# A change to a kernel

A Trainium2 kernel in Tile. Each change is traced through the code before it is run; then its result is given, and at the end why.

## The inputs

From the reference program:

~~~python
D_MODEL = 2048
BATCH = 1
SEQ = 256
DEPTH = 1
CHUNK = 64
Q_BLOCK = 128
PLE_DIM = 256
EPS = 1e-6
DN_HEADS = 8
DN_HEAD_DIM = 128
DN_WIDTH = DN_HEADS * DN_HEAD_DIM
CONV_K = 4
MLA_HEADS = 8
MLA_NOPE = 128
MLA_ROPE = 64
MLA_V = 128
KV_RANK = 512
MLA_WIDTH = MLA_HEADS * MLA_V
ROPE_BASE = 10000.0
D_FF = 4 * D_MODEL
IN_SIZES = (DN_WIDTH, DN_WIDTH, DN_WIDTH, DN_WIDTH, DN_HEADS, DN_HEADS,
            MLA_HEADS * (MLA_NOPE + MLA_ROPE), KV_RANK, MLA_ROPE, D_MODEL, D_MODEL)
D_IN = sum(IN_SIZES)
kernel_name = "hybrid_gdn_mla_parallel_block"
_drawn_inputs = setup_inputs
def setup_inputs(seed: int = 0) -> dict:
    key = jax.random.key(seed)
    ks = iter(jax.random.split(key, 40))
    f32 = jnp.float32
    def nrm(shape, fan_in):
        return jax.random.normal(next(ks), shape, f32) * (fan_in ** -0.5)
    def gain(n):
        return 1.0 + 0.02 * jax.random.normal(next(ks), (DEPTH, n), f32)
    x = jax.random.normal(next(ks), (BATCH, SEQ, D_MODEL), f32)
    p = jax.random.normal(next(ks), (DEPTH, BATCH, SEQ, PLE_DIM), f32)
    offset = jax.random.randint(next(ks), (BATCH,), 0, 4096, dtype=jnp.int32)
    positions = offset[:, None] + jnp.arange(SEQ, dtype=jnp.int32)[None, :]
    dt = jnp.exp(jax.random.uniform(next(ks), (DEPTH, DN_HEADS), f32,
                                    minval=math.log(1e-3), maxval=math.log(0.1)))
    dt_bias = dt + jnp.log(-jnp.expm1(-dt))
    a_log = jnp.log(jax.random.uniform(next(ks), (DEPTH, DN_HEADS), f32, minval=1.0, maxval=16.0))
    return {
        "x": x,
        "p": p,
        "positions": positions,
        "mix_norm": gain(D_MODEL),
        "w_in": nrm((DEPTH, D_MODEL, D_IN), D_MODEL),
        "conv_w": nrm((DEPTH, CONV_K, 3 * DN_WIDTH), CONV_K),
        "dt_bias": dt_bias,
        "a_log": a_log,
        "dn_out_norm": gain(DN_HEAD_DIM),
        "ckv_norm": gain(KV_RANK),
        "w_kv_up": nrm((DEPTH, KV_RANK, MLA_HEADS * (MLA_NOPE + MLA_V)), KV_RANK),
        "q_nope_norm": gain(MLA_NOPE),
        "q_rope_norm": gain(MLA_ROPE),
        "k_nope_norm": gain(MLA_NOPE),
        "k_rope_norm": gain(MLA_ROPE),
        "w_branch_a": nrm((DEPTH, DN_WIDTH, D_MODEL), DN_WIDTH),
        "w_branch_b": nrm((DEPTH, MLA_WIDTH, D_MODEL), MLA_WIDTH),
        "w_out": nrm((DEPTH, D_MODEL, D_MODEL), D_MODEL),
        "mlp_norm": gain(D_MODEL),
        "w_mlp_up": nrm((DEPTH, D_MODEL, D_FF), D_MODEL),
        "w_mlp_down": nrm((DEPTH, D_FF, D_MODEL), D_FF),
        "ple_norm": gain(D_MODEL),
        "w_ple_gate": nrm((DEPTH, D_MODEL, D_MODEL), D_MODEL),
        "w_ple": nrm((DEPTH, PLE_DIM, D_MODEL), PLE_DIM),
    }
def setup_inputs(seed=0):
    import zlib
    import numpy as np
    out = dict(_drawn_inputs(seed))
    spreads = {}
    factors = {'mix_norm': 4.806,
     'dn_out_norm': 21.584,
     'ckv_norm': 31.628,
     'q_nope_norm': 30.144,
     'q_rope_norm': 49.169,
     'k_nope_norm': 30.826,
     'k_rope_norm': 45.279,
     'mlp_norm': 13.577,
     'ple_norm': 200.0,
     'w_ple_gate': 23.128,
     'p': 8.0,
     'w_ple': 8.0}
    for name, (base, spread) in spreads.items():
        noise = np.random.default_rng([zlib.crc32(name.encode()), seed]).standard_normal(out[name].shape)
        drawn = base * np.exp(spread * noise) if base else spread * noise
        out[name] = __import__('jax').numpy.asarray(drawn.astype(out[name].dtype))
    for name, factor in factors.items():
        out[name] = (out[name] * factor).astype(out[name].dtype)
    return out
~~~

## The kernel

This version passes the check below. Parts that the changes do not touch are left out, as marked.

~~~python
from contextlib import ExitStack
import numpy as np
import concourse.bass as bass
import concourse.tile as tile
from concourse import mybir
from concourse._compat import with_exitstack
F32 = mybir.dt.float32
F32R = mybir.dt.float32r
I32 = mybir.dt.int32
AF = mybir.ActivationFunctionType
ALU = mybir.AluOpType
AX = mybir.AxisListType
PSUM = bass.MemoryType.PSUM
P = 128
T = 256
NT = 2
D = 2048
KD = D // P
EPS = 1e-6
# ... lines 20 to 25 left out
C_K = 1024
C_V = 2048
C_Z = 3072
C_B = 4096
C_MQ = 4112
C_CKV = 5648
C_KR = 6160
C_GA = 6224
C_GB = 8272
LEVELS = (1, 2, 4, 8, 16, 32, 64)
NPIECE = 5
# ... lines 37 to 39 left out
def _constants():
    i = np.arange(P)
    row, col = i[:, None], i[None, :]
    cols, at, n = [], {}, 0
    def put(name, a):
        nonlocal n
        a = np.broadcast_to(np.asarray(a, np.float32), (P, a.shape[-1]))
        at[name] = (n, n + a.shape[-1])
        n += a.shape[-1]
        cols.append(a)
    put("ident", np.eye(P))
    put("c_mid", ((row >= 64) & (row <= col)) * 1.0 - ((col < row) & (row < 64)) * 1.0)
    put("c_from", (row <= col) * 1.0)
    put("c_to", (row > col) * 1.0)
    put("cap", np.where(col >= row, 0.0, -BIG))
    put("blk", np.where((row < 64) & (col >= 64), -BIG, 0.0))
# ... lines 56 to 61 stand in the diff
    pieces, left = [], 1.0 / (2.0 * np.pi)
    for _ in range(NPIECE):
        c = float(_round12(left))
        pieces.append(c)
        left -= c
    put("turn", np.array(pieces)[None])
    return np.ascontiguousarray(np.concatenate(cols, axis=1), np.float32), at
CST, AT = _constants()
@with_exitstack
def hybrid_block(ctx: ExitStack, tc: tile.TileContext, a, dbg=None):
# ... lines 72 to 74 left out
    w_in = a["w_in"][0]
    cpool = ctx.enter_context(tc.tile_pool(name="cpool", bufs=1))
    wpool = ctx.enter_context(tc.tile_pool(name="wpool", bufs=1))
    lpool = ctx.enter_context(tc.tile_pool(name="lpool", bufs=1))
# ... lines 79 to 111 stand in the diff
        nc.gpsimd.dma_start(grow[r0 : r0 + n, :], a[name][0].rearrange("(r p) -> r p", p=P))
# ... lines 113 to 119 stand in the diff
    nc.gpsimd.dma_start(hw[:, 0:8], a["a_log"][0].partition_broadcast(P))
    nc.gpsimd.dma_start(hw[:, 8:16], a["dt_bias"][0].partition_broadcast(P))
    nc.gpsimd.dma_start(rg[:, 0, :], a["q_rope_norm"][0].partition_broadcast(P))
    nc.gpsimd.dma_start(rg[:, 1, :], a["k_rope_norm"][0].partition_broadcast(P))
    posi = cpool.tile([P, NT], I32, name="posi")
    with nc.allow_non_contiguous_dma(reason="256 positions"):
# ... lines 126 to 136 stand in the diff
    def rsqrt(src, n, mul, add, name, post=None):
        v = small(n, f"{name}v")
        nc.vector.tensor_scalar(v, src, float(mul), float(add), ALU.mult, ALU.add)
        h = small(n, f"{name}h", I32)
        nc.vector.tensor_scalar(h, v.bitcast(I32), 1, None, ALU.logical_shift_right)
        y = small(n, f"{name}y")
        nc.vector.tensor_scalar(y.bitcast(I32), h, -1.0, float(0x5F3759DF), ALU.mult, ALU.add)
        for it in range(3):
            u = small(n, f"{name}u")
            nc.vector.scalar_tensor_tensor(u, y, -0.5, y, ALU.mult, ALU.mult)
            nc.vector.tensor_tensor(u, u, v, ALU.mult)
            y2 = small(n, f"{name}y")
            nc.vector.scalar_tensor_tensor(y2, u, 1.5, y, ALU.add, ALU.mult)
            y = y2
        if post is not None:
            y2 = small(n, f"{name}y")
            nc.vector.tensor_scalar(y2, y, float(post), None, ALU.mult)
            y = y2
        return y
    def split(hi, lo, src, scale=None):
        if scale is None:
            nc.scalar.copy(hi, src)
            nc.vector.tensor_tensor(lo, src, hi.bitcast(F32), ALU.subtract)
# ... lines 160 to 166 stand in the diff
                for tb in range(NT):
                    nc.tensor.transpose(
                        tp[:, k * T + tb * P : k * T + (tb + 1) * P],
                        src[:, tb, (2 * j + k) * P : (2 * j + k + 1) * P],
                        ident,
                    )
            if scales is None:
                split(hi[:, 2 * j : 2 * j + 2, :].rearrange("p a b -> p (a b)"),
                      lo[:, 2 * j : 2 * j + 2, :].rearrange("p a b -> p (a b)"), tp)
            else:
# ... lines 177 to 190 stand in the diff
            self.tiles[n] = (hi, lo)
# ... lines 192 to 215 stand in the diff
        def load(i):
            g, k = steps[i]
            t = wpool.tile([P, 2, 512], F32, tag="raw", name=f"raw{i}", bufs=RAW_BUFS)
# ... lines 219 to 226 left out
        def cut(i):
            g, k = steps[i]
            t = raws.pop(i)[:, :, : g.n]
            hi = wpool.tile([P, 2, 512], F32R, tag="whi", name=f"whi{i}", bufs=SPLIT_BUFS)
            lo = wpool.tile([P, 2, 512], F32R, tag="wlo", name=f"wlo{i}", bufs=SPLIT_BUFS)
            split(hi[:, :, : g.n], lo[:, :, : g.n], t)
            parts[i] = (hi, lo)
# ... lines 234 to 245 stand in the diff
                if g.before:
                    g.before()
                ps = [psA.tile([P, 512], F32, tag="mm", name=f"ps{i}_{tb}") for tb in range(NT)]
# ... lines 249 to 254 stand in the diff
                        nc.tensor.matmul(
# ... lines 256 to 264 stand in the diff
    def total_rsqrt(ss, name):
        tot = small(NT, f"{name}t")
        nc.vector.tensor_reduce(tot, ss, AX.X, ALU.add)
# ... lines 268 to 285 stand in the diff
        posf = small(NT, "posf")
        nc.vector.tensor_copy(posf, posi)
        ang = small(64, "ang")
        for tb in range(NT):
            nc.vector.tensor_scalar(ang[:, tb * 32 : (tb + 1) * 32], C("inv"),
                                    posf[:, tb : tb + 1], None, ALU.mult)
        yield
        a1 = small(64, "ang1", F32R)
# ... lines 294 to 300 stand in the diff
                C("turn").unsqueeze(2).to_broadcast([P, NPIECE, 64]), ALU.mult)
# ... lines 302 to 308 stand in the diff
        f = small(64, "turnf")
        nc.vector.tensor_reduce(f, prod.rearrange("p a b c -> p c (a b)"), AX.X, ALU.add)
        for i, off in enumerate((0.25, 0.0)):
            g_ = small(64, "turng")
# ... lines 313 to 320 left out
    def rope(dst, src, tb, nh, name):
# ... lines 322 to 330 left out
        t4 = mid(f"rt4{name}", shape=(P, nh, 32), tag="ropet", bufs=4)
        nc.vector.tensor_tensor(t3, x2, cos, ALU.mult)
        nc.vector.tensor_tensor(t4, x1, sin, ALU.mult)
        nc.vector.tensor_tensor(dst[:, :, 32:64], t3, t4, ALU.add)
# ... lines 335 to 353 stand in the diff
            nc.vector.tensor_scalar(ab[:, tb, :], ps[tb][:, 0:16], rxc[tb], None, ALU.mult)
            nc.vector.tensor_scalar(kr[:, tb, :], ps[tb][:, 16:80], rxc[tb], None, ALU.mult)
        def work():
            yield from rotary_tables()
            ss = small(NT, "krs")
            for tb in range(NT):
                squares_n(kr[:, tb, :], ss[:, tb : tb + 1], ROPE, f"kr{tb}")
            r = rsqrt(ss, NT, 1.0 / ROPE, EPS, "rkr")
            yield
            kd = mid("krd", shape=(P, NT, ROPE), tag="krd", bufs=1)
            for tb in range(NT):
                nc.vector.scalar_tensor_tensor(kr[:, tb, :], kr[:, tb, :], r[:, tb : tb + 1],
                                               rg[:, 1, :], ALU.mult, ALU.mult)
                rope(kd[:, tb, :].unsqueeze(1), kr[:, tb, :].unsqueeze(1), tb, 1, f"k{tb}")
            yield
            tp = bank("tp_kr")
# ... lines 370 to 378 stand in the diff
    def evac_mq(g, ps):
        q = big(f"mq{g}", shape=(P, NT, 2, QW))
        for tb in range(NT):
            nc.scalar.activation(q[:, tb].rearrange("p a b -> p (a b)"), ps[tb], AF.Copy, scale=rxc[tb])
        def work():
            ss = small(8, "mqs")
# ... lines 385 to 403 left out
            for tb in range(NT):
                for e in range(2):
                    nc.tensor.transpose(tn[:, e * T + tb * P : e * T + (tb + 1) * P], q[:, tb, e, 0:HD], ident)
                    nc.tensor.transpose(tr[:ROPE, e * T + tb * P : e * T + (tb + 1) * P], rot[:, tb, e, :], ident)
            mla["qn"][g] = mid(f"qnT{g}")
            nc.scalar.activation(mla["qn"][g], tn, AF.Copy, scale=gain("q_nope_norm"))
# ... lines 410 to 417 stand in the diff
        mla["v"][g] = v
        ss = small(4, "kns")
        for tb in range(NT):
# ... lines 421 to 423 left out
        def work():
            for tb in range(NT):
                for e in range(2):
                    squares_n(kn[:, tb, e, :], ss[:, 2 * tb + e : 2 * tb + e + 1], HD, f"kn{g}{tb}{e}")
            r = rsqrt(ss, 4, 1.0 / HD, EPS, "rkn")
            yield
            nc.vector.tensor_tensor(kn.rearrange("p a b c -> p (a b) c"), kn.rearrange("p a b c -> p (a b) c"),
                                    r.unsqueeze(2).to_broadcast([P, 4, HD]), ALU.mult)
            tn = bank(f"tp_kn{g}")
            for tb in range(NT):
                for e in range(2):
                    nc.tensor.transpose(tn[:, e * T + tb * P : e * T + (tb + 1) * P], kn[:, tb, e, :], ident)
# ... lines 436 to 448 stand in the diff
            for e in range(2):
# ... lines 450 to 489 stand in the diff
    gmid = cpool.tile([P, NT, NH], F32, name="gmid")
    efrom = cpool.tile([P, NT, NH], F32, name="efrom")
    eto = cpool.tile([P, NT, NH], F32, name="eto")
    def gates():
# ... lines 494 to 498 left out
        nc.vector.tensor_scalar(t[:, 0], t[:, 0], 1.0, None, ALU.add)
        nc.vector.reciprocal(beta, t[:, 0])
# ... lines 501 to 508 stand in the diff
        nc.vector.tensor_tensor(s, e, d, ALU.mult)
        nc.vector.tensor_tensor(z, s, s, ALU.mult)
# ... lines 511 to 519 left out
        ps = bank("gsum")[:, : 6 * NH].rearrange("p (b m h) -> p b m h", b=NT, m=3)
        for tb in range(NT):
# ... lines 522 to 527 left out
    gdn = [dict() for _ in range(2)]
    def evac_conv(kind, half, ps):
# ... lines 530 to 536 stand in the diff
            tp = bank(f"tp_cv{kind}{half}{pair}").rearrange("p (h t) -> p h t", h=2)
            for e in range(2):
# ... lines 539 to 541 left out
            for e in range(2):
                h = 2 * pair + e
                ct = "qkv".index(kind) * 8 + half * 4 + h
                w = lambda s: convw[:, (3 - s) * 24 + ct : (3 - s) * 24 + ct + 1]
                nc.scalar.activation(acc[:, h, :], tp[:, e, :], AF.Copy, scale=w(0))
# ... lines 547 to 554 stand in the diff
        if kind == "q":
            g["qT"] = act
# ... lines 557 to 562 stand in the diff
                    nc.tensor.matmul(ps[:, tb * 4 + h : tb * 4 + h + 1], sq[:, h, tb * P : (tb + 1) * P], ones,
                                     start=True, stop=True)
            r = rsqrt(ps[:, 0:8], 8, 1.0, EPS, f"l2{kind}", post=HD**-0.5 if kind == "q" else None)
            rk = mid(f"r{kind}{half}", shape=(P, NT, 4), tag=f"r{kind}", bufs=2)
# ... lines 567 to 569 left out
        if kind in "kv":
            tm = big(f"tm{kind}{half}", shape=(P, NT, 4, HD))
            for tb in range(NT):
                tp = bank(f"tp_tm{kind}{half}{tb}")
                for h in range(4):
                    nc.tensor.transpose(tp[:, h * P : (h + 1) * P], act[:, h, tb * P : (tb + 1) * P], ident)
                if kind == "v":
                    nc.scalar.copy(tm[:, tb].rearrange("p a b -> p (a b)"), tp)
                else:
                    nc.vector.tensor_tensor(tm[:, tb], tp.rearrange("p (h d) -> p h d", h=4),
                                            rk[:, tb].unsqueeze(2).to_broadcast([P, 4, HD]), ALU.mult)
# ... lines 581 to 587 stand in the diff
                    for tb in range(NT):
                        nc.tensor.transpose(tp[:, e * T + tb * P : e * T + (tb + 1) * P],
                                            tm[:, tb, 2 * pair + e, :], ident)
                nc.scalar.copy(kT[:, 2 * pair : 2 * pair + 2, :].rearrange("p a b -> p (a b)"), tp)
# ... lines 592 to 597 left out
    v4 = lambda t: t.rearrange("p (h d) -> p h d", h=4)
    def inverse(half, tb):
        g = gdn[half]
        kT, qT = g["kT"], g["qT"]
        ts = slice(tb * P, (tb + 1) * P)
        ps = bank(f"gr{half}{tb}")
# ... lines 604 to 608 left out
        for h in range(4):
            c = half * 4 + h
            hs = slice(h * P, (h + 1) * P)
# ... lines 612 to 616 left out
        for pair in range(2):
# ... lines 618 to 622 left out
            for e in range(2):
                h = 2 * pair + e
                c = half * 4 + h
                hs = slice(h * P, (h + 1) * P)
# ... lines 627 to 631 left out
        lv = lambda b: C(f"lv{b}").unsqueeze(1).to_broadcast([P, 4, P])
        idb = ident.unsqueeze(1).to_broadcast([P, 4, P])
        def masked(b):
# ... lines 635 to 685 stand in the diff
        g = gdn[half]
        kT, qT, k, v = g["kT"], g["qT"], g["k"], g["v"]
        o = big(f"o{half}", shape=(P, NT, 512))
        o_tm[half] = o
        state = None
        for tb in range(NT):
# ... lines 692 to 704 left out
            for h in range(4):
                hs = slice(h * P, (h + 1) * P)
                nc.tensor.matmul(ps[:, hs], g["inv_t", tb][:, hs], r[:, hs], start=True, stop=True)
# ... lines 708 to 710 left out
            rq = g["rq"][:, tb]
# ... lines 712 to 722 left out
            for h in range(4):
                hs = slice(h * P, (h + 1) * P)
# ... lines 725 to 729 left out
            if tb == 0:
                kd = mid(f"kd{half}")
                nc.vector.tensor_tensor(v4(kd), k[:, 0], per_head(heads(eto, 0, half)), ALU.mult)
                ps = bank(f"st{half}")
                for h in range(4):
                    hs = slice(h * P, (h + 1) * P)
                    nc.tensor.matmul(ps[:, hs], kd[:, hs], vn[:, hs], start=True, stop=True)
# ... lines 737 to 749 stand in the diff
            for h in range(4):
                squares_n(o[:, tb, h * P : (h + 1) * P], ss[:, 4 * tb + h : 4 * tb + h + 1], HD, f"o{half}{tb}{h}")
            yield
        r = rsqrt(ss, 8, 1.0 / HD, EPS, "ro")
        yield
        for tb in range(NT):
# ... lines 756 to 765 stand in the diff
        for tb in range(NT):
            nc.scalar.activation(s[:, tb, :], ps[tb], AF.Sigmoid, scale=rxc[tb])
        store[n] = s
    def evac_bb(n, ps):
        for tb in range(NT):
            nc.vector.tensor_tensor(yb[n][:, tb, :], ps[tb], yb[n][:, tb, :], ALU.mult)
    def evac_ba(n, ps):
# ... lines 773 to 792 stand in the diff
            nc.vector.tensor_copy(r1, total_rsqrt(ss1, "r1"))
# ... lines 794 to 848 stand in the diff
    r2c = [r2[:, tb : tb + 1] for tb in range(NT)]
    def evac_down(c, n, ps):
# ... lines 851 to 856 left out
    pT = Acts("pT", 2, per=2)
    pw = [None] * 4
    def load_p():
        t = wide("pt", shape=(P, NT, T))
        nc.sync.dma_start(t, a["p"][0][0].rearrange("(b p) d -> p b d", p=P))
        hi, lo = pT.alloc(0, wide)
        tp = bank("tp_p")
        for k in range(2):
# ... lines 865 to 870 stand in the diff
            nc.scalar.copy(t[:, tb, :], ps[tb])
        pw[n] = t
    def evac_ple(n, ps):
        s = wide(f"sg{n}", shape=(P, NT, 512))
        for tb in range(NT):
# ... lines 876 to 879 left out
    def up(c):
        for n in range(4):
            before = enter_mlp if c == 0 and n == 0 else None
# ... lines 883 to 918 left out
~~~

## The check

Each version is built for the chip and then run in the instruction-level simulator with its race detector on. The run must end, and the outputs must be finite and agree with the reference within bounds. A version can fail by a data race, a semaphore race, a deadlock, NaN or inf, wrong values, a read of memory that it has not written, or a refusal by the build. The simulator fills memory that was never written with NaN and refuses most reads of bytes that still belong to an earlier tile. Tile gives a tile its slot at its first write; tiles of one tag take their slots in the order in which the code first writes them, while other ready work may be reordered; a deadlock over slots is found when the kernel is built. The race detector takes semaphore waits and drains, with what follows from them, as order. Queue order serves between TensorE's matmuls and transposes, except in the row-tile case below; on another engine it does not order a compute instruction's write after an earlier compute instruction's read, whatever the distance. It also counts as data races, when nothing orders them, two engines on one PSUM bank and 32-partition quadrant, reads included; two matmuls from different row tiles of one tiling mode into one bank and quadrant; and two Pool instructions in which different Q7 cores both read or both write the same 16 partitions, the cores being counted from each operand's start partition. A wait on an engine's compute instruction covers its earlier compute instructions. Most reads of SBUF or PSUM bytes last written under another tensor's name are refused, padding included.

## Change 1, to the kernel above

~~~diff
--- before.py
+++ after.py
@@ -56,6 +56,11 @@
     for b in LEVELS:
         same = row // (2 * b) == col // (2 * b)
         put(f"lv{b}", same * ((row // b) % 2 == 0) * ((col // b) % 2 == 1) * 1.0)
+    for b in LEVELS[1:-1]:
+        put(f"bd{b}", (row // (2 * b) == col // (2 * b)) * 1.0)
+    for b in LEVELS[:-1]:
+        put(f"one{b}", ((row // b) % 2 == 0) * 1.0 * np.ones((1, 1)))
+        put(f"two{b}", ((row // b) % 2 == 1) * 1.0 * np.ones((1, 1)))
     half = ROPE // 2
     e = (-np.arange(half, dtype=np.float32) / np.float32(half)).astype(np.float64)
     put("inv", np.power(10000.0, e).astype(np.float32)[None])
@@ -79,33 +84,35 @@
     tiny = ctx.enter_context(tc.tile_pool(name="tiny", bufs=2))
     psA = ctx.enter_context(tc.tile_pool(name="psA", bufs=4, space=PSUM))
     psB = ctx.enter_context(tc.tile_pool(name="psB", bufs=4, space=PSUM))
-    RAW_BUFS, SPLIT_BUFS, BIG_BUFS = 6, 3, 22
+    RAW_BUFS, SPLIT_BUFS, AHEAD, BIG_BUFS = 5, 4, 3, 23
     def big(name, dt=F32, shape=(P, 1024)):
         return lpool.tile(list(shape), dt, tag="b4", name=name, bufs=BIG_BUFS)
     def bank(name):
         return psB.tile([P, 512], F32, tag="ms", name=name)
     def small(n, name, dt=F32):
-        return tiny.tile([P, n], dt, tag=f"t{name}", name=name)
+        return tiny.tile([P, n], dt, tag=f"t{name}", name=name, bufs=1 if n == 64 else 2)
     def dump(name, ap):
         if name in dbg:
             nc.sync.dma_start(dbg[name], ap)
-    xs = []
-    for n in range(4):
+    def load_x(n, eng):
         t = big(f"x{n}", shape=(P, NT, 512))
-        nc.sync.dma_start(t, x[:, n * 512 : (n + 1) * 512].rearrange("(b p) d -> p b d", p=P))
-        xs.append(t)
+        eng.dma_start(t, x[:, n * 512 : (n + 1) * 512].rearrange("(b p) d -> p b d", p=P))
+        return t
     cst = cpool.tile([P, CST.shape[1]], F32, name="cst")
     nc.scalar.dma_start(cst[:, :P], a["cst"][:, :P])
+    gmix = big("gmix", shape=(KD, P))
+    nc.scalar.dma_start(gmix, a["mix_norm"][0].rearrange("(r p) -> r p", p=P))
+    x_in = [load_x(n, nc.scalar) for n in range(4)]
     nc.gpsimd.dma_start(cst[:, P:], a["cst"][:, P:])
     def C(name):
         lo, hi = AT[name]
         return cst[:, lo:hi]
     ident = C("ident")
-    rows = (("mix_norm", 16), ("mlp_norm", 16), ("ple_norm", 16), ("ckv_norm", 4),
+    rows = (("mlp_norm", 16), ("ple_norm", 16), ("ckv_norm", 4),
             ("dn_out_norm", 1), ("q_nope_norm", 1), ("k_nope_norm", 1))
     nrows = sum(n for _, n in rows)
-    grow = cpool.tile([nrows, P], F32, name="grow")
-    crow = cpool.tile([96, P], F32, name="crow")
+    rowt = big("rowt", shape=(P, 2, P))
+    grow, crow = rowt[:nrows, 0, :], rowt[:96, 1, :]
     gcol = {}
     r0 = 0
     for name, n in rows:
@@ -113,7 +120,8 @@
         gcol[name] = r0
         r0 += n
     nc.gpsimd.dma_start(crow, a["conv_w"][0].rearrange("k (c p) -> (k c) p", p=P))
-    gains = cpool.tile([P, nrows], F32, name="gains")
+    gains = cpool.tile([P, nrows + KD], F32, name="gains")
+    gcol["mix_norm"] = nrows
     convw = cpool.tile([P, 96], F32, name="convw")
     hw = cpool.tile([P, 16], F32, name="hw")
     rg = cpool.tile([P, 2, ROPE], F32, name="rg")
@@ -126,11 +134,16 @@
         nc.gpsimd.dma_start(posi, a["positions"][0].rearrange("(b p) -> p b", p=P))
     ones = cpool.tile([P, 1], F32, name="ones")
     nc.vector.memset(ones, 1.0)
-    tp = bank("tp_gain")
-    nc.tensor.transpose(tp[:, :nrows], grow, ident[:nrows, :nrows])
-    nc.tensor.transpose(tp[:, 64:160], crow, ident[:96, :96])
-    nc.vector.tensor_copy(gains, tp[:, :nrows])
-    nc.vector.tensor_copy(convw, tp[:, 64:160])
+    tp = bank("tp_mix")
+    nc.tensor.transpose(tp[:, :KD], gmix, ident[:KD, :KD])
+    nc.vector.tensor_copy(gains[:, nrows:], tp[:, :KD])
+    def gain_columns():
+        tp = bank("tp_gain")
+        nc.tensor.transpose(tp[:, :nrows], grow, ident[:nrows, :nrows])
+        nc.tensor.transpose(tp[:, 64:160], crow, ident[:96, :96])
+        nc.vector.tensor_copy(gains[:, :nrows], tp[:, :nrows])
+        nc.vector.tensor_copy(convw, tp[:, 64:160])
+        yield
     def gain(name, k=0):
         c = gcol[name] + k
         return gains[:, c : c + 1]
@@ -160,7 +173,7 @@
         else:
             nc.scalar.activation(hi, src, AF.Copy, scale=scale)
             nc.vector.scalar_tensor_tensor(lo, src, scale, hi.bitcast(F32), ALU.mult, ALU.subtract)
-    def to_feature_major(src, hi, lo, name, scales=None):
+    def to_feature_major(src, hi, lo, name, scales=None, done=None, k0=0):
         for j in range(src.shape[2] // (2 * P)):
             tp = bank(f"tp_{name}{j}")
             for k in range(2):
@@ -177,14 +190,17 @@
                 for k in range(2):
                     split(hi[:, 2 * j + k, :], lo[:, 2 * j + k, :], tp[:, k * T : (k + 1) * T],
                           scales[2 * j + k])
-            yield
-    def run(g):
-        for _ in g:
-            pass
+            if done is not None:
+                done.ready.update((k0 + 2 * j, k0 + 2 * j + 1))
+            yield
     class Acts:
         def __init__(self, name, nk, per=4):
             self.name, self.per = name, per
             self.tiles = [None] * (nk // per)
+            self.ready = set()
+        def fill(self, n, src, scales=None, pool=None):
+            hi, lo = self.alloc(n, pool)
+            return to_feature_major(src, hi, lo, f"{self.name}{n}", scales, self, n * self.per)
         def alloc(self, n, pool=None):
             hi = (pool or big)(f"{self.name}h{n}", F32R, (P, self.per, T))
             lo = (pool or big)(f"{self.name}l{n}", F32R, (P, self.per, T))
@@ -192,24 +208,38 @@
             return hi, lo
         def at(self, k, part, tb):
             return self.tiles[k // self.per][part][:, k % self.per, tb * P : (tb + 1) * P]
-    side = []
-    def weave(n):
-        for _ in range(n):
-            while side:
+    class Lane:
+        def __init__(self):
+            self.work, self.last, self.gap = [], -9, 2
+        def add(self, *gens):
+            self.work.extend(gens)
+        def step(self):
+            while self.work:
                 try:
-                    next(side[0])
-                    break
+                    return next(self.work[0]) is not False
                 except StopIteration:
-                    side.pop(0)
-            else:
-                return
-    def drain():
-        while side:
-            weave(1)
+                    self.work.pop(0)
+            return False
+    lanes = [Lane() for _ in range(4)]
+    L_MLA, L_CONV, L_SOLVE, L_TURN = lanes
+    clock = [0, 0]
+    def weave(force=False):
+        clock[0] += 1
+        for i in range(len(lanes)):
+            n = (clock[1] + i) % len(lanes)
+            if (force or clock[0] - lanes[n].last >= lanes[n].gap) and lanes[n].step():
+                lanes[n].last = clock[0]
+                clock[1] = n + 1
+                return True
+        return False
+    def until(cond):
+        while not cond():
+            if not weave(True):
+                raise RuntimeError("side work cannot go on")
     class Group:
-        def __init__(self, acts, w, c0, n, nk, evac, weave=0, before=None, w2=None):
+        def __init__(self, acts, w, c0, n, nk, evac, before=None, w2=None):
             self.acts, self.w, self.c0, self.n, self.nk = acts, w, c0, n, nk
-            self.evac, self.weave, self.before, self.w2 = evac, weave, before, w2
+            self.evac, self.before, self.w2 = evac, before, w2
     def stream(groups):
         steps = [(g, k) for g in groups for k in range(0, g.nk, 2)]
         raws, parts = {}, {}
@@ -234,12 +264,12 @@
         n = len(steps)
         for i in range(min(RAW_BUFS, n)):
             load(i)
-        for i in range(min(2, n)):
+        for i in range(min(AHEAD, n)):
             cut(i)
         ps = None
         for i, (g, k0) in enumerate(steps):
-            if i + 2 < n:
-                cut(i + 2)
+            if i + AHEAD < n:
+                cut(i + AHEAD)
             if i + RAW_BUFS < n:
                 load(i + RAW_BUFS)
             if k0 == 0:
@@ -249,6 +279,7 @@
             hi, lo = parts.pop(i)
             for j in range(2):
                 k = k0 + j
+                until(lambda: k in g.acts.ready)
                 for tb in range(NT):
                     o = ps[tb][:, : g.n]
                     for n_, (part, w) in enumerate(((0, hi), (0, lo), (1, hi))):
@@ -256,9 +287,11 @@
                             o, g.acts.at(k, part, tb), w[:, j, : g.n],
                             start=(k == 0 and n_ == 0), stop=(k == g.nk - 1 and n_ == 2),
                         )
+                if j == 0:
+                    weave()
             if k0 + 2 >= g.nk:
                 g.evac([p_[:, : g.n] for p_ in ps])
-            weave(g.weave)
+            weave()
     def squares(src, dst, name):
         junk = tiny.tile([P, 512], F32, tag="junk", name=f"junk_{name}", bufs=1)
         nc.scalar.activation(junk, src, AF.Square, accum_out=dst)
@@ -268,18 +301,25 @@
         return rsqrt(tot, NT, 1.0 / D, EPS, name)
     hT = Acts("hT", KD)
     ss0 = cpool.tile([P, NT, 4], F32, name="ss0")
-    for n in range(4):
-        hi, lo = hT.alloc(n)
-        run(to_feature_major(xs[n], hi, lo, f"h{n}", [gain("mix_norm", 4 * n + k) for k in range(4)]))
-    for n in range(4):
-        for tb in range(NT):
-            squares(xs[n][:, tb, :], ss0[:, tb, n : n + 1], f"x{n}{tb}")
     rx = cpool.tile([P, NT], F32, name="rx")
-    nc.vector.tensor_copy(rx, total_rsqrt(ss0, "rx"))
     rxc = [rx[:, tb : tb + 1] for tb in range(NT)]
+    done = set()
+    def normed():
+        for n in range(4):
+            yield from hT.fill(n, x_in[n], [gain("mix_norm", 4 * n + k) for k in range(4)])
+            for tb in range(NT):
+                squares(x_in[n][:, tb, :], ss0[:, tb, n : n + 1], f"x{n}{tb}")
+            yield
+        nc.vector.tensor_copy(rx, total_rsqrt(ss0, "rx"))
+        done.add("rx")
+        yield
+    L_TURN.add(normed())
+    L_TURN.gap = 1
+    for _ in range(3):
+        weave(True)
     mix = ExitStack()
     mpool = mix.enter_context(tc.tile_pool(name="mpool", bufs=1))
-    def mid(name, dt=F32, shape=(P, 512), tag="b2", bufs=18):
+    def mid(name, dt=F32, shape=(P, 512), tag="b2", bufs=16):
         return mpool.tile(list(shape), dt, tag=tag, name=name, bufs=bufs)
     trig = cpool.tile([P, 2, NT, 32], F32, name="trig")
     def rotary_tables():
@@ -294,7 +334,7 @@
         nc.vector.tensor_copy(a1, ang)
         a2 = small(64, "ang2")
         nc.vector.tensor_tensor(a2, ang, a1.bitcast(F32), ALU.subtract)
-        prod = mid("prod", shape=(P, 2, NPIECE, 64), tag="trig", bufs=2)
+        prod = big("prod", shape=(P, 2, NPIECE, 64))
         for i, s in enumerate((a1.bitcast(F32), a2)):
             nc.vector.tensor_tensor(
                 prod[:, i], s.unsqueeze(1).to_broadcast([P, NPIECE, 64]),
@@ -302,7 +342,7 @@
         yield
         magic = float(1.5 * 2**23)
         flat = prod.rearrange("p a b c -> p (a b c)")
-        whole = mid("whole", shape=(P, 2 * NPIECE * 64), tag="trig", bufs=2)
+        whole = big("whole", shape=(P, 2 * NPIECE * 64))
         nc.vector.tensor_scalar(whole, flat, magic, -magic, ALU.add, ALU.add)
         nc.vector.tensor_tensor(flat, flat, whole, ALU.subtract)
         yield
@@ -335,19 +375,23 @@
     cT = Acts("cT", 4)
     krT = cpool.tile([ROPE, T], F32, name="krT")
     ab = cpool.tile([P, NT, 16], F32, name="ab")
-    mla = {"qn": [None] * 4, "qr": [None] * 4, "kn": [None] * 4, "v": [None] * 4}
+    mla = {"kr": False, "ob": 0, "qn": [None] * 4, "qr": [None] * 4, "kn": [None] * 4, "v": [None] * 4}
     def evac_ckv(ps):
+        until(lambda: "rx" in done)
         t = big("ckv", shape=(P, NT, 512))
         for tb in range(NT):
             nc.scalar.activation(t[:, tb, :], ps[tb], AF.Copy, scale=rxc[tb])
-        ss = small(NT, "ckvs")
-        for tb in range(NT):
-            squares(t[:, tb, :], ss[:, tb : tb + 1], f"ckv{tb}")
-        r = rsqrt(ss, NT, 1.0 / 512, EPS, "rckv")
-        for tb in range(NT):
-            nc.vector.tensor_scalar(t[:, tb, :], t[:, tb, :], r[:, tb : tb + 1], None, ALU.mult)
-        hi, lo = cT.alloc(0)
-        run(to_feature_major(t, hi, lo, "ckv", [gain("ckv_norm", k) for k in range(4)]))
+        def work():
+            ss = small(NT, "ckvs")
+            for tb in range(NT):
+                squares(t[:, tb, :], ss[:, tb : tb + 1], f"ckv{tb}")
+            yield
+            r = rsqrt(ss, NT, 1.0 / 512, EPS, "rckv")
+            for tb in range(NT):
+                nc.vector.tensor_scalar(t[:, tb, :], t[:, tb, :], r[:, tb : tb + 1], None, ALU.mult)
+            yield
+            yield from cT.fill(0, t, [gain("ckv_norm", k) for k in range(4)])
+        L_MLA.add(work())
     def evac_small(ps):
         kr = mid("kr", shape=(P, NT, ROPE), tag="kr", bufs=2)
         for tb in range(NT):
@@ -370,9 +414,10 @@
             for tb in range(NT):
                 nc.tensor.transpose(tp[:ROPE, tb * P : (tb + 1) * P], kd[:, tb, :], ident)
             nc.vector.tensor_copy(krT, tp[:ROPE, :T])
-            yield
-        side.append(work())
-        side.append(gates())
+            mla["kr"] = True
+            yield
+        L_MLA.add(work())
+        L_CONV.add(gates())
     def squares_n(src, dst, n, name):
         junk = tiny.tile([P, 512], F32, tag="junk", name=f"junk_{name}", bufs=1)
         nc.scalar.activation(junk[:, :n], src, AF.Square, accum_out=dst)
@@ -410,8 +455,8 @@
             mla["qr"][g] = mid(f"qrT{g}", shape=(ROPE, 512))
             nc.vector.tensor_copy(mla["qr"][g], tr[:ROPE, :])
             yield
-        side.append(work())
-    obT = Acts("obT", 8, per=2)
+        L_MLA.add(work())
+    obT = Acts("obT", 8)
     def evac_kv(g, ps):
         kn = mid(f"kn{g}", shape=(P, NT, 2, HD))
         v = mid(f"vb{g}", shape=(P, NT, 2, HD))
@@ -436,13 +481,13 @@
             mla["kn"][g] = mid(f"knT{g}")
             nc.scalar.activation(mla["kn"][g], tn, AF.Copy, scale=gain("k_nope_norm"))
             yield
+            while not mla["kr"]:
+                yield False
             yield from attention(g)
-        side.append(work())
+        L_MLA.add(work())
     def attention(g):
         qn, qr, kn, v = (mla[c][g] for c in ("qn", "qr", "kn", "v"))
-        ptA, ptB = bank(f"ptA{g}"), None
-        pt0 = mid(f"pt0{g}", shape=(P, 2, T))
-        pt1 = mid(f"pt1{g}", shape=(P, 2, P), tag="b1", bufs=2)
+        prs = []
         for qb in range(NT):
             nk = (qb + 1) * P
             sc = bank(f"sc{g}{qb}").rearrange("p (e k) -> p e k", e=2)
@@ -450,40 +495,44 @@
                 qs = slice(e * T + qb * P, e * T + (qb + 1) * P)
                 nc.tensor.matmul(sc[:, e, :nk], qn[:, qs], kn[:, e * T : e * T + nk], start=True, stop=False)
                 nc.tensor.matmul(sc[:, e, :nk], qr[:, qs], krT[:, :nk], start=False, stop=True)
-            yield
             diag = sc[:, :, qb * P : (qb + 1) * P]
             nc.vector.tensor_tensor(diag, diag, C("blk").unsqueeze(1).to_broadcast([P, 2, P]), ALU.add)
             mx = small(2, "smx")
             nc.vector.tensor_reduce(mx, sc[:, :, :nk], AX.X, ALU.max)
             nm = small(2, "snm")
             nc.vector.tensor_scalar(nm, mx, -SCALE, None, ALU.mult)
-            yield
             pr = mid(f"pr{g}{qb}", shape=(P, 2, T))
             sm = small(2, "ssm")
             for e in range(2):
                 nc.scalar.activation(pr[:, e, :nk], sc[:, e, :nk], AF.Exp, bias=nm[:, e : e + 1], scale=SCALE,
                                      accum_out=sm[:, e : e + 1])
+            prs.append(pr)
+            yield
             rs = small(2, "srs")
             nc.vector.reciprocal(rs, sm)
             for e in range(2):
                 nc.vector.tensor_scalar(pr[:, e, :nk], pr[:, e, :nk], rs[:, e : e + 1], None, ALU.mult)
             yield
-            if qb == 1:
-                ptB = bank(f"ptB{g}")
-            for e in range(2):
-                nc.tensor.transpose(ptA[:, e * T + qb * P : e * T + (qb + 1) * P], pr[:, e, 0:P], ident)
-                if qb == 1:
-                    nc.tensor.transpose(ptB[:, e * P : (e + 1) * P], pr[:, e, P:T], ident)
-            yield
-        nc.scalar.copy(pt0.rearrange("p a b -> p (a b)"), ptA)
-        nc.vector.tensor_copy(pt1.rearrange("p a b -> p (a b)"), ptB[:, :T])
+        pt0 = mid(f"pt0{g}", shape=(P, 2, T))
+        pt1 = mid(f"pt1{g}", shape=(P, 2, P), tag="b1", bufs=2)
+        pA, pB = bank(f"ptA{g}"), bank(f"ptB{g}")
+        for e in range(2):
+            for qb in range(NT):
+                nc.tensor.transpose(pA[:, e * T + qb * P : e * T + (qb + 1) * P], prs[qb][:, e, 0:P], ident)
+            nc.tensor.transpose(pB[:, e * P : (e + 1) * P], prs[1][:, e, P:T], ident)
+        nc.scalar.copy(pt0.rearrange("p a b -> p (a b)"), pA)
+        nc.vector.tensor_copy(pt1.rearrange("p a b -> p (a b)"), pB[:, :T])
         yield
         ov = bank(f"ov{g}")
         for e in range(2):
             nc.tensor.matmul(ov[:, e * T : (e + 1) * T], v[:, 0, e, :], pt0[:, e, :], start=True, stop=False)
             nc.tensor.matmul(ov[:, e * T + P : (e + 1) * T], v[:, 1, e, :], pt1[:, e, :], start=False, stop=True)
-        hi, lo = obT.alloc(g, mid)
-        split(hi.rearrange("p a b -> p (a b)"), lo.rearrange("p a b -> p (a b)"), ov)
+        if g % 2 == 0:
+            obT.alloc(g // 2)
+        hi, lo = (t[:, 2 * (g % 2) : 2 * (g % 2) + 2, :].rearrange("p a b -> p (a b)") for t in obT.tiles[g // 2])
+        split(hi, lo, ov)
+        obT.ready.update((2 * g, 2 * g + 1))
+        mla["ob"] += 1
         yield
     beta = cpool.tile([P, NT, NH], F32, name="beta")
     gate = cpool.tile([P, NT, NH], F32, name="gate")
@@ -501,8 +550,8 @@
         u, e = t[:, 1], t[:, 2]
         nc.vector.tensor_tensor(u, ab[:, :, 8:16], hb(8), ALU.add)
         nc.vector.scalar_tensor_tensor(e, u, -1.0, u, ALU.mult, ALU.min)
-        yield
         nc.scalar.activation(e, e, AF.Exp)
+        yield
         d, s, z, q = t[:, 3], t[:, 4], t[:, 5], t[:, 6]
         nc.vector.tensor_scalar(d, e, 2.0, None, ALU.add)
         nc.vector.reciprocal(d, d)
@@ -530,7 +579,7 @@
         ev = big(f"ev{kind}{half}", shape=(P, NT, 512))
         for tb in range(NT):
             nc.scalar.activation(ev[:, tb, :], ps[tb], AF.Copy, scale=rxc[tb])
-        side.append(conv(kind, half, ev))
+        L_CONV.add(conv(kind, half, ev))
     def conv(kind, half, ev):
         acc = big(f"cv{kind}{half}", shape=(P, 4, T))
         for pair in range(2):
@@ -547,8 +596,8 @@
                 for s in (1, 2, 3):
                     nc.vector.scalar_tensor_tensor(acc[:, h, s:], tp[:, e, : T - s], w(s), acc[:, h, s:],
                                                    ALU.mult, ALU.add)
-                yield
-        act = big(f"sl{kind}{half}", shape=(P, 4, T))
+            yield
+        act = acc
         nc.scalar.activation(act.rearrange("p a b -> p (a b)"), acc.rearrange("p a b -> p (a b)"), AF.Silu)
         yield
         g = gdn[half]
@@ -557,6 +606,7 @@
         if kind in "qk":
             sq = big(f"sq{kind}{half}", shape=(P, 4, T))
             nc.scalar.activation(sq.rearrange("p a b -> p (a b)"), act.rearrange("p a b -> p (a b)"), AF.Square)
+            yield
             ps = bank(f"l2{kind}{half}")
             for tb in range(NT):
                 for h in range(4):
@@ -581,7 +631,7 @@
                 yield
             g[kind] = tm
         if kind == "k":
-            kT = big(f"kT{half}", shape=(P, 4, T))
+            kT = act
             for pair in range(2):
                 tp = bank(f"tp_kT{half}{pair}")
                 for e in range(2):
@@ -635,51 +685,65 @@
             n = mid(f"n{half}{tb}_{b}")
             nc.vector.tensor_tensor(v4(n), v4(at), lv(b), ALU.mult)
             return n
+        def packed(name, b):
+            return mid(f"{name}{half}{tb}_{b}", shape=(P, 4, b), tag=name, bufs=2)
         inv_t = mid(f"e{half}{tb}_1")
         n = masked(1)
         nc.vector.tensor_tensor(v4(inv_t), idb, v4(n), ALU.subtract)
         yield
-        inv = None
-        for b in LEVELS[1:]:
-            tp = bank(f"ti{half}{tb}_{b}")
-            if inv is None:
-                inv = mid(f"d{half}{tb}_1")
+        cols = None
+        for b in LEVELS[:-1]:
+            ps = bank(f"tx{half}{tb}_{b}")[:, : 4 * b].rearrange("p (h c) -> p h c", h=4)
+            for h in range(4):
+                nc.tensor.matmul(ps[:, h, :], n[:, h * P : (h + 1) * P], ones if cols is None else cols[:, h, :],
+                                 start=True, stop=True)
+            if b > 1:
+                xx = packed("xx", b)
+                nc.scalar.copy(xx, ps)
+                yield
+                ps = bank(f"td{half}{tb}_{b}")[:, : 4 * b].rearrange("p (h c) -> p h c", h=4)
                 for h in range(4):
-                    hs = slice(h * P, (h + 1) * P)
-                    nc.tensor.transpose(tp[:, hs], inv_t[:, hs], ident)
-                nc.scalar.copy(inv, tp)
-                yield
-                tp = bank(f"tx{half}{tb}_{b}")
-            n = masked(b)
-            for h in range(4):
-                hs = slice(h * P, (h + 1) * P)
-                nc.tensor.matmul(tp[:, hs], n[:, hs], inv[:, hs], start=True, stop=True)
-            xx = mid(f"xx{half}{tb}_{b}")
-            nc.scalar.copy(xx, tp)
-            yield
-            tp = bank(f"td{half}{tb}_{b}")
-            if b != LEVELS[-1]:
+                    nc.tensor.matmul(ps[:, h, :], inv_t[:, h * P : (h + 1) * P], xx[:, h, :], start=True, stop=True)
+            cols2 = packed("cols", 2 * b)
+            if cols is None:
+                one = C("one1").unsqueeze(1).to_broadcast([P, 4, 1])
+                two = C("two1").unsqueeze(1).to_broadcast([P, 4, 1])
+                nc.vector.scalar_tensor_tensor(cols2[:, :, 0:1], ps, -1.0, one, ALU.mult, ALU.add)
+                nc.vector.tensor_copy(cols2[:, :, 1:2], two)
+            else:
+                nc.vector.scalar_tensor_tensor(cols2[:, :, 0:b], cols, C(f"one{b}"), ps, ALU.mult, ALU.subtract)
+                nc.vector.tensor_scalar(cols2[:, :, b : 2 * b], cols, C(f"two{b}"), None, ALU.mult)
+                nb = P // (2 * b)
+                full = mid(f"d{half}{tb}_{b}")
                 for h in range(4):
-                    hs = slice(h * P, (h + 1) * P)
-                    nc.tensor.matmul(tp[:, hs], inv_t[:, hs], xx[:, hs], start=True, stop=True)
-                inv2 = mid(f"d{half}{tb}_{b}")
-                nc.vector.tensor_tensor(inv2, inv, tp, ALU.subtract)
+                    nc.vector.tensor_tensor(
+                        full[:, h * P : (h + 1) * P].rearrange("p (n c) -> p n c", n=nb),
+                        cols2[:, h, :].unsqueeze(1).to_broadcast([P, nb, 2 * b]),
+                        C(f"bd{b}").rearrange("p (n c) -> p n c", n=nb), ALU.mult)
+                n = masked(2 * b)
                 yield
                 tp = bank(f"te{half}{tb}_{b}")
                 for h in range(4):
                     hs = slice(h * P, (h + 1) * P)
-                    nc.tensor.transpose(tp[:, hs], inv2[:, hs], ident)
-                inv_t2 = mid(f"e{half}{tb}_{b}")
-                nc.scalar.copy(inv_t2, tp)
-                inv = inv2
-            else:
-                for h in range(4):
-                    hs = slice(h * P, (h + 1) * P)
-                    nc.tensor.matmul(tp[:, hs], xx[:, hs], inv_t[:, hs], start=True, stop=True)
-                inv_t2 = mid(f"e{half}{tb}_{b}")
-                nc.vector.tensor_tensor(inv_t2, inv_t, tp, ALU.subtract)
-            inv_t = inv_t2
-            yield
+                    nc.tensor.transpose(tp[:, hs], full[:, hs], ident)
+                inv_t = mid(f"e{half}{tb}_{b}")
+                nc.scalar.copy(inv_t, tp)
+            if b == 1:
+                n = masked(2)
+            cols = cols2
+            yield
+        b = LEVELS[-1]
+        ps = bank(f"tx{half}{tb}_{b}")[:, : 4 * b].rearrange("p (h c) -> p h c", h=4)
+        for h in range(4):
+            nc.tensor.matmul(ps[:, h, :], n[:, h * P : (h + 1) * P], cols[:, h, 0:b], start=True, stop=True)
+        xx = packed("xx", b)
+        nc.scalar.copy(xx, ps)
+        yield
+        ps = bank(f"td{half}{tb}_{b}")[:b, : 4 * b].rearrange("p (h c) -> p h c", h=4)
+        for h in range(4):
+            nc.tensor.matmul(ps[:, h, :], xx[:, h, :], inv_t[:, h * P + b : (h + 1) * P], start=True, stop=True)
+        nc.vector.tensor_scalar(v4(inv_t)[:b, :, b:], ps, -1.0, None, ALU.mult)
+        yield
         g["inv_t", tb] = inv_t
     o_tm = [None, None]
     def recur(half):
@@ -737,13 +801,16 @@
                 state = mid(f"st{half}")
                 nc.scalar.copy(state, ps)
                 yield
-    oaT = Acts("oaT", 8, per=2)
+        g["done"] = True
+    oaT = Acts("oaT", 8)
     def evac_z(half, ps):
         z = big(f"z{half}", shape=(P, NT, 512))
         for tb in range(NT):
             nc.scalar.activation(z[:, tb, :], ps[tb], AF.Silu, scale=rxc[tb])
-        side.append(gated(half, z))
+        L_SOLVE.add(gated(half, z))
     def gated(half, z):
+        while not gdn[half].get("done"):
+            yield False
         o = o_tm[half]
         ss = small(8, "os")
         for tb in range(NT):
@@ -756,10 +823,7 @@
             nc.vector.tensor_tensor(v4(o[:, tb, :]), v4(o[:, tb, :]), per_head(r[:, 4 * tb : 4 * tb + 4]), ALU.mult)
             nc.vector.tensor_tensor(o[:, tb, :], o[:, tb, :], z[:, tb, :], ALU.mult)
             yield
-        for j in range(2):
-            hi, lo = oaT.alloc(2 * half + j, mid)
-            yield from to_feature_major(o[:, :, 2 * j * P : (2 * j + 2) * P], hi, lo, f"oa{half}{j}",
-                                        [gain("dn_out_norm")] * 2)
+        yield from oaT.fill(half, o, [gain("dn_out_norm")] * 4)
     yb, ga, yT = [None] * 4, [None] * 4, Acts("yT", KD)
     def evac_gate(store, name, n, ps):
         s = big(f"{name}{n}", shape=(P, NT, 512))
@@ -773,20 +837,22 @@
         for tb in range(NT):
             nc.vector.tensor_tensor(ga[n][:, tb, :], ps[tb], ga[n][:, tb, :], ALU.mult)
             nc.vector.tensor_tensor(yb[n][:, tb, :], yb[n][:, tb, :], ga[n][:, tb, :], ALU.add)
-        hi, lo = yT.alloc(n)
-        run(to_feature_major(yb[n], hi, lo, f"y{n}"))
+        L_TURN.add(yT.fill(n, yb[n]))
     nT = Acts("nT", KD)
     ss1 = cpool.tile([P, NT, 4], F32, name="ss1")
     r1 = cpool.tile([P, NT], F32, name="r1")
     r1c = [r1[:, tb : tb + 1] for tb in range(NT)]
+    xs = [None] * 4
+    def reload_x():
+        for n in range(4):
+            xs[n] = load_x(n, nc.sync)
     def residual(n, ps, acts, ss, name, norm):
         for tb in range(NT):
             nc.vector.tensor_tensor(xs[n][:, tb, :], ps[tb], xs[n][:, tb, :], ALU.add)
             if acts is not None:
                 squares(xs[n][:, tb, :], ss[:, tb, n : n + 1], f"{name}{n}{tb}")
         if acts is not None:
-            hi, lo = acts.alloc(n)
-            run(to_feature_major(xs[n], hi, lo, f"{name}{n}", [gain(norm, 4 * n + k) for k in range(4)]))
+            L_TURN.add(acts.fill(n, xs[n], [gain(norm, 4 * n + k) for k in range(4)]))
     def evac_wo(n, ps):
         residual(n, ps, nT, ss1, "n", "mlp_norm")
         if n == 3:
@@ -794,55 +860,53 @@
     part = lambda f, *args: (lambda ps: f(*args, ps))
     wa, wb, wo = a["w_branch_a"][0], a["w_branch_b"][0], a["w_out"][0]
     wkv = a["w_kv_up"][0]
-    def chain(*gens):
-        for g in gens:
-            yield from g
     def solve(half):
+        while mla["ob"] < 4 or not all(c in gdn[half] for c in ("qT", "kT", "k", "v", "rq")):
+            yield False
         yield from inverse(half, 0)
         yield from inverse(half, 1)
         yield from recur(half)
     def evac_v(half, ps):
         evac_conv("v", half, ps)
-        side.append(solve(half))
-    W = 3
+        L_SOLVE.add(solve(half))
     groups = [
         Group(hT, w_in, C_CKV, 512, KD, evac_ckv),
         Group(hT, w_in, C_B, 80, KD, evac_small, w2=[(w_in, C_B, 16), (w_in, C_KR, 64)]),
     ]
     for g in range(4):
-        groups.append(Group(hT, w_in, C_MQ + 384 * g, 384, KD, part(evac_mq, g), W))
-    for g in range(4):
-        groups.append(Group(cT, wkv, 512 * g, 512, 4, part(evac_kv, g), W, before=drain if g == 0 else None))
+        groups.append(Group(hT, w_in, C_MQ + 384 * g, 384, KD, part(evac_mq, g)))
+        groups.append(Group(cT, wkv, 512 * g, 512, 4, part(evac_kv, g)))
     for half in range(2):
-        groups.append(Group(hT, w_in, C_K + 512 * half, 512, KD, part(evac_conv, "k", half), W))
-        groups.append(Group(hT, w_in, 512 * half, 512, KD, part(evac_conv, "q", half), W))
-        groups.append(Group(hT, w_in, C_V + 512 * half, 512, KD, part(evac_v, half), W))
+        groups.append(Group(hT, w_in, C_K + 512 * half, 512, KD, part(evac_conv, "k", half)))
+        groups.append(Group(hT, w_in, 512 * half, 512, KD, part(evac_conv, "q", half)))
+        groups.append(Group(hT, w_in, C_V + 512 * half, 512, KD, part(evac_v, half)))
     for n in range(4):
-        groups.append(Group(hT, w_in, C_GB + 512 * n, 512, KD, part(evac_gate, yb, "gb", n), W))
+        groups.append(Group(hT, w_in, C_GB + 512 * n, 512, KD, part(evac_gate, yb, "gb", n)))
     for n in range(4):
-        groups.append(Group(obT, wb, 512 * n, 512, 8, part(evac_bb, n), W))
+        groups.append(Group(obT, wb, 512 * n, 512, 8, part(evac_bb, n)))
     for half in range(2):
-        groups.append(Group(hT, w_in, C_Z + 512 * half, 512, KD, part(evac_z, half), W))
+        groups.append(Group(hT, w_in, C_Z + 512 * half, 512, KD, part(evac_z, half)))
     for n in range(4):
-        groups.append(Group(hT, w_in, C_GA + 512 * n, 512, KD, part(evac_gate, ga, "ga", n), W))
-        groups.append(Group(oaT, wa, 512 * n, 512, 8, part(evac_ba, n), W, before=drain if n == 0 else None))
+        groups.append(Group(hT, w_in, C_GA + 512 * n, 512, KD, part(evac_gate, ga, "ga", n)))
     for n in range(4):
-        groups.append(Group(yT, wo, 512 * n, 512, KD, part(evac_wo, n)))
+        groups.append(Group(oaT, wa, 512 * n, 512, 8, part(evac_ba, n)))
+    for n in range(4):
+        groups.append(Group(yT, wo, 512 * n, 512, KD, part(evac_wo, n), before=reload_x if n == 0 else None))
     wu, wd, wg, wp = a["w_mlp_up"][0], a["w_mlp_down"][0], a["w_ple_gate"][0], a["w_ple"][0]
     state = {}
     def enter_mlp():
         mix.close()
         state["pool"] = ctx.enter_context(tc.tile_pool(name="upool", bufs=1))
     def wide(name, dt=F32, shape=(P, 1024)):
-        return state["pool"].tile(list(shape), dt, tag="u4", name=name, bufs=13)
+        return state["pool"].tile(list(shape), dt, tag="u4", name=name, bufs=11)
     uT = [Acts(f"uT{c}", KD) for c in range(4)]
+    L_MLA.add(gain_columns())
     def evac_up(c, n, ps):
         r = wide(f"r{c}{n}", shape=(P, NT, 512))
         for tb in range(NT):
             nc.scalar.activation(r[:, tb, :], ps[tb], AF.Relu, scale=r1c[tb])
             nc.vector.tensor_tensor(r[:, tb, :], r[:, tb, :], r[:, tb, :], ALU.mult)
-        hi, lo = uT[c].alloc(n, wide)
-        run(to_feature_major(r, hi, lo, f"u{c}{n}"))
+        L_TURN.add(uT[c].fill(n, r, None, wide if c % 2 else None))
     gT = Acts("gT", KD)
     ss2 = cpool.tile([P, NT, 4], F32, name="ss2")
     r2 = cpool.tile([P, NT], F32, name="r2")
@@ -865,6 +929,7 @@
             for tb in range(NT):
                 nc.tensor.transpose(tp[:, k * T + tb * P : k * T + (tb + 1) * P], t[:, tb, k * P : (k + 1) * P], ident)
         split(hi.rearrange("p a b -> p (a b)"), lo.rearrange("p a b -> p (a b)"), tp)
+        pT.ready.update((0, 1))
     def evac_pw(n, ps):
         t = wide(f"pw{n}", shape=(P, NT, 512))
         for tb in range(NT):
~~~

### Trace

1. Hunks in order.
 - Constants: `bd2..bd32` (5×128 columns) and one-column `one1..one32`, `two1..two32` join `cst`.
 - Setup: raw 5, split 4 with `AHEAD` 3, tag `b4` 23, 64-wide `small` at one buffer. `gmix`, x and `rowt` sit in `b4`. `mix_norm` moves to the last 16 columns of `gains`; `gain_columns` becomes lane work.
 - `Acts.ready` and `fill`; four `Lane`s, `weave`, `until` replace `side` and `drain`.
 - `stream`: `until` before the matmuls, two weaves per step.
 - `normed`, `evac_ckv`, kr, gates and conv become lane work; `b2` is 16.
 - `attention`: transposes moved after both query blocks; `obT`, `oaT` in `b4`.
 - `conv`: `act = acc`, `kT = act`.
 - `inverse`: packed columns, tags `xx` and `cols`.
 - `solve` and `gated` wait with `yield False`; GA groups before all ba groups; x reloaded for `wo`; `wide` 11, even uT chunks in `b4`.

2. Gains. nrows = 16+16+4+1+1+1 = 39, and `gains` has 55 columns. `gcol["mix_norm"] = nrows`, so `gain("mix_norm", k)` reads 39+k, written by the copy from `tp[:, :KD]` before `normed` runs. `gain_columns` writes 0..38 and `convw`. Could a reader be traced before it? It is the first entry of `L_MLA`, added before any group evacuates. The ckv, q and k gains are read later in that same lane. `convw` is read by `conv`, which starts only after the k group, some 56 steps later. `grow` is rowt[:39,0] and `crow` rowt[:96,1], DMA-written under `rowt`, in exactly the ranges the transposes read.

3. Lanes. `step` returns False for a generator that yields False, so `until` tries the others. `hT`: three forced weaves make k 0..3 ready; `until(lambda: k in g.acts.ready)` forces the rest, and `evac_ckv` forces `rx`. `cT`: added at the CKV evacuation, forced by kv0. Can a wait be circular in the Python order? `gated` waits for `recur`'s "done", but solve(0), solve(1), gated(0), gated(1) stand in that order in `L_SOLVE`. `solve` waits for `mla["ob"]` 4 and the `gdn` entries, which `L_MLA` and `L_CONV` produce on their own. kv work waits for "kr", set by an earlier `L_MLA` entry. No circle. Gates precede conv in `L_CONV`, so beta and the exponents are traced before `solve`.

4. Packed inverse. `n` is nonzero at row first half, column second half, so n^T is X, and `inv_t` is D^T.
 - b=1: rhs `ones`, ps = X in one column; cols2 = [-X+one, two], the inverse of 2-blocks. `inv_t` = I − n is its transpose already.
 - b=2: `masked(2)` is set at the end of the first trip. tx gives X·D11 in 2 columns, td gives D22·X·D11 with zeros on first-half rows. cols·one − ps and cols·two make 4 columns. `full` spreads them over nb=32 groups under `bd2`; its transpose is D^T for 4-blocks.
 - b=32: nb=2, cols2 is 64 wide, then `masked(64)`.
 - b=64: out[c, j] = Σ xx[i,c]·inv_t[i,64+j], the transpose of D22·X·D11. Its negation goes to rows 0..63, columns 64.., where D^T held zeros.
 The algebra holds.

5. Legality there. `scalar_tensor_tensor` has one PSUM input each time, and the Trainium skill allows VectorE at most one tensor from PSUM. Scalars are [P,1] fp32. Operands start at partition 0. Tags `xx` and `cols` with two buffers: cols and cols2 are live together, the older one dead before the next, so two suffice. Each matmul group is one `start=True, stop=True`; clearing the bank's bits, as the skill's zero-region rule describes, harms no finished group.

6. Attention. sc is consumed by Exp before the yield, so no bank is held over it. pr for qb 0 is written to 128 columns and read 0:P; prs[1] is read P:T. pA at e·T+qb·P matches pt0[:, e]. In `ov`, e=0's second matmul accumulates before e=1's start clears the bits. obT slices cover all four per-tile k, `ready` set after `split`.

7. Conv reuse. Silu in place on `acc`, then `kT = act` is overwritten from `tm` after the transposes that read `act`. These are same-tile dependencies, which Tile orders from its access history.

8. `b4` slots, the tight place. Each lane advances about once per stream step. k0, q0, v0, k1, q1, v1 evacuate at steps 63, 71, 79, 87, 95, 103; gb0..3 at 111, 119, 127, 135. solve(0) begins near 85 and the printed yields alone give 38 steps for both inverses, so `o0` is first written near 127 or later. Live then: hT 8, obT 4, half 0's qT/kT/k/v 4, half 1's 4, gb 3: 23. Does `o0` as a 24th deadlock? All of half 0 is needed until after `o0`. But obT is read only by the bb matmuls, which need `psA`, not `b4`. Even with gb3's evacuation waiting behind `o0` and holding two banks, the other two serve bb0, bb1, bb2, evacuated into yb0..2 already written, and then bb3's matmuls. That frees four slots, so work ready elsewhere ends the wait. The hidden yields make the exact step unknown.

9. GA phase. At ga2: hT 8, yb 4, ga 3, z 2, o0 1, half 1's 4 = 22; o1 makes 23. ga3 is written after hT's last matmul, with 8 slots coming free. oaT 4, yb 4, ga 4, yT 8 give 20. At `wo`: yT 8, xs 4, nT 8 = 20. First MLP chunk: nT 8, xs 4, uT0 8 = 20. These fit.

10. Step 8 took bb as independent of gb3; only bb3's evacuation needs yb[3], and its matmuls do not, so the argument stands.

11. `b2` 16. Code order at worst: three waiting kn/v pairs 6, plus qn, qr, kn, v, two pr, pt0: about 13. `enter_mlp` closes `mpool` after the ba groups have forced all of `oaT`, so no lane still uses it. One-buffer 64-wide tiles: printed uses are distinct names or one per trip; lines 313 to 320 are left out.

12. Space. The mix phase grows by raw −4, split +8, big +4, b2 −4, trig −5, packed +4, cst +2.6, rows −1, less the 64-wide savings: some 3 KiB. The total cannot be formed from the printed lines. The later phase's net is smaller still, with `wide` −8.

13. Weighing. Riskiest is `b4` at `o0`; obT's reads in bb, which need no new `b4` slot, close it. Next come unseen space and unseen 64-wide allocations. The arithmetic, the lane order and first writes hold, so the forecast is that the check will be passed.

Verdict before the run: it passes the check (chance of passing: 71 in 100).

### Result

The version passed the check.

## Why change 1 passed

A near version read memory that it had not written, or went out of bounds:

~~~text
RuntimeError: Attempt to read data for sbuf tensor rx_110 (id: 20) accessed memory that's uninitialized
~~~

From that version to this one:

~~~diff
--- before.py
+++ after.py
@@ -211,5 +211,5 @@
     class Lane:
         def __init__(self):
-            self.work, self.last = [], -9
+            self.work, self.last, self.gap = [], -9, 2
         def add(self, *gens):
             self.work.extend(gens)
@@ -223,5 +223,4 @@
     lanes = [Lane() for _ in range(4)]
     L_MLA, L_CONV, L_SOLVE, L_TURN = lanes
-    GAP = 2
     clock = [0, 0]
     def weave(force=False):
@@ -229,5 +228,5 @@
         for i in range(len(lanes)):
             n = (clock[1] + i) % len(lanes)
-            if (force or clock[0] - lanes[n].last >= GAP) and lanes[n].step():
+            if (force or clock[0] - lanes[n].last >= lanes[n].gap) and lanes[n].step():
                 lanes[n].last = clock[0]
                 clock[1] = n + 1
@@ -305,14 +304,18 @@
     rx = cpool.tile([P, NT], F32, name="rx")
     rxc = [rx[:, tb : tb + 1] for tb in range(NT)]
+    done = set()
     def normed():
         for n in range(4):
             yield from hT.fill(n, x_in[n], [gain("mix_norm", 4 * n + k) for k in range(4)])
-        for n in range(4):
             for tb in range(NT):
                 squares(x_in[n][:, tb, :], ss0[:, tb, n : n + 1], f"x{n}{tb}")
             yield
         nc.vector.tensor_copy(rx, total_rsqrt(ss0, "rx"))
+        done.add("rx")
         yield
     L_TURN.add(normed())
+    L_TURN.gap = 1
+    for _ in range(3):
+        weave(True)
     mix = ExitStack()
     mpool = mix.enter_context(tc.tile_pool(name="mpool", bufs=1))
@@ -375,4 +378,5 @@
     mla = {"kr": False, "ob": 0, "qn": [None] * 4, "qr": [None] * 4, "kn": [None] * 4, "v": [None] * 4}
     def evac_ckv(ps):
+        until(lambda: "rx" in done)
         t = big("ckv", shape=(P, NT, 512))
         for tb in range(NT):
~~~

The place most likely to break is the read of `rxc[tb]` in `evac_ckv`. This change makes `rx` lane work: `normed` writes it with its final `nc.vector.tensor_copy(rx, ...)`, which is traced only when the lane is stepped that far. Tile can order a read only after a write already traced.

The group's matmuls force `normed` only through `until(lambda: k in g.acts.ready)`, which covers the fills and not `rx`.

In the near version all eight fill yields came first, then four `squares` yields, then `rx` in the 13th step. `GAP = 2` lets the lane move at most every second `weave`, unless forced. Through CKV's eight stream steps that gives eight steps before the evacuation, so `evac_ckv` was traced before `rx` had a writer. The message names `rx_110` as uninitialized; that this was `evac_ckv`'s read is likely, since it is the first user of `rxc`.

Here `until(lambda: "rx" in done)` precedes the read, and `done.add("rx")` follows the copy. The three forced weaves and `L_TURN.gap = 1` probably finish it earlier: 10 steps remain, against 15 weaves before that evacuation, one of them taken by `gain_columns`. The `until` makes it certain.

The rule, that a read needs a writer traced earlier, rests on the code's tracing order and the message.

On a chip. No chip run of this version is shown, and a pass in the simulator leaves that open.

The trace in hindsight. Step 3 decided it: "`evac_ckv` forces `rx`" closes the near version's fault, though the last step ranks `b4` at `o0` as riskier.

Step 2 is false in one count: conv "starts only after the k group, some 56 steps later". 8 + 8 + 4×(8+2) = 56 steps come before the k group, which evacuates at the end of its eighth, 64 steps in (index 63, as step 8 has it).

Step 8's "near 85" and "near 127", and step 11's "about 13", are guesses resting on left-out yields and lines. Step 12's total rests on left-out tiles.

The pass settles that the build found room and no slot deadlock, and that the packed inverse agrees within bounds. It does not show whether `o0` ever waited for a slot.

To carry over, when a value's computation moves into a generator that is stepped on demand: check that the step that writes that value is traced before every reader, for instance by forcing it ahead of the first one; forcing only an earlier product of the same generator, here `hT`'s ready set, does not cover it.
